# A change to a kernel

A Trainium2 kernel in raw Bass. Each change is traced through the code before it is run; then its result is given, and at the end why.

## The inputs

From the reference program:

~~~python
D_MODEL = 1024
BATCH = 1
SEQ = 512
DEPTH = 2
N_A_LAYERS = DEPTH // 2
N_B_LAYERS = DEPTH - N_A_LAYERS
EPS = 1e-5
N_MOD = 9
D_FF = 2816
FFN_HALF = 0.5
SSM_EXPAND = 2
D_INNER = SSM_EXPAND * D_MODEL
SSM_HEADDIM = 64
SSM_HEADS = D_INNER // SSM_HEADDIM
SSM_GROUPS = 8
SSM_STATE = 128
CONV_WIDTH = 4
CHUNK = 128
CONV_DIM = D_INNER + 2 * SSM_GROUPS * SSM_STATE
IN_PROJ_DIM = D_INNER + CONV_DIM + SSM_HEADS
ATT_HEADS = 16
KV_HEADS = 4
HEAD_DIM = 64
WINDOW = 128
kernel_name = "yoco_mamba2_swa_sink_macaron_adaln"
_drawn_inputs = setup_inputs
def setup_inputs(seed: int = 0) -> dict:
    key = jax.random.key(seed)
    ks = jax.random.split(key, 32)
    f32 = jnp.float32
    nrm = lambda k, shape, s: jax.random.normal(k, shape, f32) * s
    D = D_MODEL
    dt0 = jnp.exp(jax.random.uniform(ks[10], (N_A_LAYERS, SSM_HEADS), f32,
                                     np.log(1e-3), np.log(1e-1)))
    dt_bias = dt0 + jnp.log(-jnp.expm1(-dt0))
    return {
        "x": nrm(ks[0], (BATCH, SEQ, D), 1.0),
        "c": nrm(ks[1], (BATCH, D), 1.0),
        "ffn_norm_w": 1.0 + nrm(ks[2], (DEPTH, 2, D), 0.02),
        "ffn_w_gu": nrm(ks[3], (DEPTH, 2, D, 2 * D_FF), D ** -0.5),
        "ffn_w_down": nrm(ks[4], (DEPTH, 2, D_FF, D), D_FF ** -0.5),
        "mod_w": nrm(ks[5], (DEPTH, D, N_MOD * D), 0.5 * D ** -0.5),
        "mod_b": nrm(ks[6], (DEPTH, N_MOD * D), 0.02),
        "mix_norm_w": 1.0 + nrm(ks[7], (DEPTH, D), 0.02),
        "ssm_w_in": nrm(ks[8], (N_A_LAYERS, D, IN_PROJ_DIM), D ** -0.5),
        "ssm_conv_w": nrm(ks[9], (N_A_LAYERS, CONV_WIDTH, CONV_DIM), CONV_WIDTH ** -0.5),
        "ssm_conv_b": nrm(ks[11], (N_A_LAYERS, CONV_DIM), 0.02),
        "ssm_dt_bias": dt_bias,
        "ssm_a_log": jnp.log(jax.random.uniform(ks[12], (N_A_LAYERS, SSM_HEADS), f32, 1.0, 16.0)),
        "ssm_d": 1.0 + nrm(ks[13], (N_A_LAYERS, SSM_HEADS), 0.1),
        "ssm_norm_w": 1.0 + nrm(ks[14], (N_A_LAYERS, D_INNER), 0.02),
        "ssm_w_out": nrm(ks[15], (N_A_LAYERS, D_INNER, D), D_INNER ** -0.5),
        "kv_norm_w": 1.0 + nrm(ks[16], (D,), 0.02),
        "kv_mod_w": nrm(ks[17], (D, 2 * D), 0.5 * D ** -0.5),
        "kv_mod_b": nrm(ks[18], (2 * D,), 0.02),
        "w_kv": nrm(ks[19], (D, 2 * KV_HEADS * HEAD_DIM), D ** -0.5),
        "b_kv": nrm(ks[20], (2 * KV_HEADS * HEAD_DIM,), 0.02),
        "attn_w_q": nrm(ks[21], (N_B_LAYERS, D, ATT_HEADS * HEAD_DIM), D ** -0.5),
        "attn_b_q": nrm(ks[22], (N_B_LAYERS, ATT_HEADS * HEAD_DIM), 0.02),
        "attn_sinks": nrm(ks[23], (N_B_LAYERS, ATT_HEADS), 0.5),
        "attn_w_o": nrm(ks[24], (N_B_LAYERS, ATT_HEADS * HEAD_DIM, D), (ATT_HEADS * HEAD_DIM) ** -0.5),
        "attn_b_o": nrm(ks[25], (N_B_LAYERS, D), 0.02),
        "final_norm_w": 1.0 + nrm(ks[26], (D,), 0.02),
    }
def setup_inputs(seed=0):
    import zlib
    import numpy as np
    out = dict(_drawn_inputs(seed))
    spreads = {}
    factors = {'ffn_norm_w': 8.0,
     'mix_norm_w': 6.58,
     'ssm_conv_b': 21.217,
     'ssm_d': 200.0,
     'ssm_norm_w': 26.613,
     'kv_norm_w': 21.356,
     'kv_mod_b': 8.0,
     'b_kv': 64.0,
     'attn_b_q': 8.0,
     'attn_sinks': 200.0,
     'attn_b_o': 64.0,
     'final_norm_w': 23.397}
    for name, (base, spread) in spreads.items():
        noise = np.random.default_rng([zlib.crc32(name.encode()), seed]).standard_normal(out[name].shape)
        drawn = base * np.exp(spread * noise) if base else spread * noise
        out[name] = __import__('jax').numpy.asarray(drawn.astype(out[name].dtype))
    for name, factor in factors.items():
        out[name] = (out[name] * factor).astype(out[name].dtype)
    return out
~~~

## The kernel

This version passes the check below. Parts that the changes do not touch are left out, as marked.

~~~python
from contextlib import ExitStack
import concourse.bass as bass
from concourse import mybir
F32 = mybir.dt.float32
F32R = mybir.dt.float32r
ALU = mybir.AluOpType
ACT = mybir.ActivationFunctionType
AX = mybir.AxisListType
P = 128
D = 1024
T = 512
DT = D // P
# ... lines 13 to 15 left out
HEADS, GROUPS, HPG, HDIM = 32, 8, 4, 64
NCH = T // P
# ... lines 18 to 20 left out
RING = 4
ONE = 1
SLAB = 8 * P
GU_SLABS = 2 * FT
DOWN_SPJ = 3
FFN_SLABS = GU_SLABS + DOWN_SPJ * DT
IN_SLABS = 6 * GROUPS
OUT_SLABS = 2 * DT
# ... lines 29 to 32 left out
S_IN = S_FFN0 + FFN_SLABS
S_OUT = S_IN + IN_SLABS
S_FFN1 = S_OUT + OUT_SLABS
S_KV = S_FFN1 + FFN_SLABS
# ... lines 37 to 43 left out
NMOD = 20
# ... lines 45 to 56 left out
SSM_CONV = GROUPS * 4 * 5
# ... lines 58 to 61 left out
def trunk(nc, w_stream, w_mod, w_dt, x_in, c_in, cols_in, ssm_cols_in, ssm_rows_in, att_rows_in, out):
    ctx = ExitStack()
    with ctx:
        def sem(name):
            return ctx.enter_context(nc.semaphore(name))
        def sb(stack, name, shape, dt=F32):
            return stack.enter_context(nc.sbuf_tensor(name, shape, dt))
        ones = sb(ctx, "ones", [P, P])
# ... lines 70 to 72 left out
        mod = sb(ctx, "mod", [P, NMOD, DT])
# ... lines 74 to 78 left out
        h_hi = sb(ctx, "h_hi", [P, DT, T], F32R)
        h_lo = sb(ctx, "h_lo", [P, DT, T], F32R)
# ... lines 81 to 83 left out
        tmp = sb(ctx, "tmp", [P, 2, T])
        sumsq = sb(ctx, "sumsq", [P, T])
# ... lines 86 to 97 left out
        with ExitStack() as s:
            y_hi = sb(s, "y_hi", [P, 16, T], F32R)
            y_lo = sb(s, "y_lo", [P, 16, T], F32R)
            xs = sb(s, "xs", [P, 2, 2, T])
            bc = sb(s, "bc", [P, 2, 2, T])
            zs = sb(s, "zs", [P, 2, T])
            with ExitStack() as r:
                wdt = sb(r, "wdt", [P, DT, HEADS])
                wdt_hi = sb(r, "wdt_hi", [P, DT, HEADS], F32R)
                wdt_lo = sb(r, "wdt_lo", [P, DT, HEADS], F32R)
# ... lines 108 to 133 stand in the diff
            with ExitStack() as r:
                sb(r, "gap", [P, 2 * D])
                hkv_hi = sb(r, "hkv_hi", [P, DT, T], F32R)
                hkv_lo = sb(r, "hkv_lo", [P, DT, T], F32R)
            q_all = sb(s, "q_all", [P, DT, T])
            q_cur = sb(s, "q_cur", [P, 2, T])
            o_hi = sb(s, "o_hi", [P, DT, T], F32R)
# ... lines 141 to 150 left out
        bank = [ctx.enter_context(nc.psum_tensor(f"bank{i}", [P, T], F32)) for i in range(8)]
        raw_loaded = [sem(f"raw_loaded{i}") for i in range(RING)]
        w_hi, w_lo, slab_used = sem("w_hi"), sem("w_lo"), sem("slab_used")
        in_loaded, c_loaded, x_loaded = sem("in_loaded"), sem("c_loaded"), sem("x_loaded")
        ssm_loaded, att_loaded = sem("ssm_loaded"), sem("att_loaded")
        consts, c_ready = sem("consts"), sem("c_ready")
        mod_loaded = [sem("mod_loaded0"), sem("mod_loaded1")]
        first_loaded = [sem(f"first_loaded{i}") for i in range(8 * MOD_FIRST)]
        first_sq_ready = sem("first_sq_ready")
        mod_step, mod_col = sem("mod_step"), sem("mod_col")
        col_step = sem("col_step")
        half_done = sem("half_done")
        ss_step, sq_ready, x_ready, stat_done, rs_step = (
            sem("ss_step"), sem("sq_ready"), sem("x_ready"), sem("stat_done"), sem("rs_step"))
        t_ready, h_hi_ready, h_lo_ready = sem("t_ready"), sem("h_hi_ready"), sem("h_lo_ready")
        silu_done, a_ready, a_hi_ready, a_lo_ready = (
            sem("silu_done"), sem("a_ready"), sem("a_hi_ready"), sem("a_lo_ready"))
        out_ready, out_stored = sem("out_ready"), sem("out_stored")
# ... lines 169 to 172 left out
        def prep_hi(act, b4, l, width=SLAB):
            s = l % RING
            act.wait_ge(raw_loaded[s], 16 * (b4 + l // RING) + 16)
            act.wait_ge(slab_used, 4 * b4 + l + 1)
            nc.scalar.activation(w_hi_sb[:, s, 0:width], raw[:, s, 0:width], ACT.Copy).then_inc(w_hi, 1)
        def prep_lo(dve, b4, l, width=SLAB):
            s = l % RING
            dve.wait_ge(w_hi, 4 * b4 + l + 1)
            nc.vector.tensor_tensor(w_lo_sb[:, s, 0:width], raw[:, s, 0:width], w_hi_sb[:, s, 0:width],
                                    ALU.subtract).then_inc(w_lo, 1)
# ... lines 183 to 186 left out
        def use_slab(pe, b4, l, ps, m_hi, m_lo, k0=0, tiles=8, ktiles=8, ready=None):
            s = l % RING
            pe.wait_ge(w_lo, 4 * b4 + l + 1)
            for k in range(tiles):
                if ready is not None:
                    ready(k0 + k)
                w = slice(k * P, (k + 1) * P)
                mm = product3(ps, w_hi_sb[:, s, w], w_lo_sb[:, s, w], m_hi[:, k0 + k, :], m_lo[:, k0 + k, :],
                              k0 + k == 0, k0 + k == ktiles - 1)
            mm.then_inc(slab_used, 1)
        half = (slice(0, T // 2), slice(T // 2, T))
        h_before = (0, 8, 24, 40, 56, 64, 80)
        def x_before(st):
            return 9 * (st - 1)
        def rs_before(st):
            return 4 * st - 2 if st else 0
        def use_pair_half(pe, b4, l, banks, m_hi, m_lo, hf, ready=None):
            for k in range(8):
# ... lines 205 to 207 left out
                for q in range(2):
# ... lines 209 to 211 left out
                    mm = product3(banks[q][:, half[hf]], w_hi_sb[:, s, w], w_lo_sb[:, s, w],
# ... lines 213 to 215 left out
        def use_pair(pe, b4, l, banks, m_hi, m_lo, ready=None):
# ... lines 217 to 357 left out
        def project_scalar(act, n0, spj, st, last=False):
# ... lines 359 to 374 left out
        def project_vector(dve, n0, spj, gate, st, last=False, mod0=None):
# ... lines 376 to 441 left out
        def ffn_scalar(act, k, n0, st, mod0=None, halved=False, last=False):
            def turn(i, v, part, first=False):
                b4 = n0 // 4 + i
# ... lines 445 to 466 left out
        def ffn_vector(dve, k, n0, g, st, mod0, cols_before, halved=False, last=False):
            def turn(i, v, part, first=False):
                b4 = n0 // 4 + i
# ... lines 470 to 478 left out
                def leave(u):
                    f = 2 * i + u
                    dve.wait_ge(silu_done, FT * k + f + 1)
                    dve.wait_ge(slab_used, RING + 4 * b4 + 2 * u + 2)
                    dve.wait_ge(a_lo_ready, ONE + FT * k + f)
                    nc.vector.tensor_tensor(tmp[:, 1, :], tmp[:, 0, :], bank[2 * u + 1][:, :],
                                            ALU.mult).then_inc(a_ready, 1)
                    dve.wait_ge(a_hi_ready, FT * k + f + 1)
                    nc.vector.tensor_tensor(a_lo[:, f, :], tmp[:, 1, :], a_hi[:, f, :],
                                            ALU.subtract).then_inc(a_lo_ready, 1)
# ... lines 489 to 499 left out
                if part == 1:
                    mod_collect(dve, v)
            ffn_turns(dve, mod0, turn, halved)
            dve.wait_ge(mod_col, g + 1)
            nc.vector.tensor_scalar(gate_col[:, :], mod[:, g, :], 0.5, None, ALU.mult).then_inc(col_step, 1)
            dve.wait_ge(col_step, cols_before + 1)
            project_vector(dve, n0 + GU_SLABS, DOWN_SPJ, lambda j: gate_col[:, j:j + 1], st, last, down_mod(mod0))
        wdt_split, dtp_done, soft_act, soft_dve, dec_done = (
            sem("wdt_split"), sem("dtp_done"), sem("soft_act"), sem("soft_dve"), sem("dec_done"))
# ... lines 509 to 553 stand in the diff
            ready = lambda j: pe.wait_ge(h_lo_ready, h_before[1] + j + 1)
            use_pair_half(pe, n4, 0, bank[0:2], h_hi, h_lo, 0, ready)
            stat_tensor(pe, 1, 1)
            use_pair_half(pe, n4, 2, bank[2:4], h_hi, h_lo, 0)
            use_pair_half(pe, n4, 0, bank[0:2], h_hi, h_lo, 1, ready)
            pe.wait_ge(wdt_split, 2)
            for k in range(DT):
                mm = product3(bank[4][0:HEADS, :], wdt_hi[:, k, :], wdt_lo[:, k, :], h_hi[:, k, :], h_lo[:, k, :],
                              k == 0, k == DT - 1)
            mm.then_inc(dtp_done, 1)
            pe.wait_ge(soft_act, 1)
            pe.wait_ge(ssm_consts, 6)
            for c in range(NCH):
                mm = nc.tensor.transpose(bank[5][:, c * HEADS:(c + 1) * HEADS], rstd[0:HEADS, chunk[c]],
# ... lines 568 to 620 stand in the diff
            return v[:, g, t, tap:tap + 1]
        def conv_tile(pp, t):
            return xs[:, pp, t, :] if t < 2 else bc[:, pp, t - 2, :]
        def conv_scalar(act, g, pp, t, used, ps):
            act.wait_ge(slab_used, used)
            nc.scalar.activation(conv_tile(pp, t), ps, ACT.Identity, bias=conv_cols(g, t, 4),
                                 scale=conv_cols(g, t, 3)).then_inc(conv_init, 1)
        def conv_vector(dve, g, pp, t, ps):
            y = conv_tile(pp, t)
            dve.wait_ge(conv_init, 4 * g + t + 1)
            for back in range(1, 4):
                if back > 1:
                    dve.wait_ge(conv_step, 3 * (4 * g + t) + back - 1)
                nc.vector.scalar_tensor_tensor(y[:, back:], ps[:, 0:T - back], conv_cols(g, t, 3 - back),
                                               y[:, back:], ALU.mult, ALU.add).then_inc(conv_step, 1)
        def silu_tiles(act, g, pp, tiles):
# ... lines 637 to 642 stand in the diff
            nc.scalar.activation(wdt_hi[:, :, :], wdt[:, :, :], ACT.Copy).then_inc(wdt_split, 1)
            conv_scalar(act, 0, 0, 0, RING + S_IN + 1, bank[0][:, :])
            conv_scalar(act, 0, 0, 1, RING + S_IN + 2, bank[1][:, :])
            prep_hi(act, n4, 4)
            prep_hi(act, n4, 5)
            act.wait_ge(dtp_done, 1)
            nc.scalar.activation(rstd[0:HEADS, :], bank[4][0:HEADS, :], ACT.Copy).then_inc(soft_act, 1)
            act.wait_ge(soft_dve, 2)
            nc.scalar.activation(soft[:, 2, :], soft[:, 1, :], ACT.Exp).then_inc(soft_act, 1)
# ... lines 652 to 683 stand in the diff
                        z_copy(s - 1)
# ... lines 685 to 701 stand in the diff
                nc.scalar.activation(rstd[:, :], bank[7][:, :], ACT.Ln, bias=eps[:, 0:1],
                                     scale=1.0 / (2 * P)).then_inc(grs_step, 1)
                act.wait_ge(grs_step, 2 * g + 1)
                nc.scalar.activation(rstd[:, :], rstd[:, :], ACT.Exp, scale=-0.5).then_inc(grs_step, 1)
# ... lines 706 to 722 stand in the diff
                    square_half(act, 2, 0)
        def ssm_vector(dve):
            n4 = S_IN // 4
            dve.wait_ge(ssm_loaded, 48)
            step = [0]
            def link(ins):
                step[0] += 1
                ins.then_inc(soft_dve, 1)
                dve.wait_ge(soft_dve, step[0])
            dve.wait_ge(wdt_split, 1)
            nc.vector.tensor_tensor(wdt_lo[:, :, :], wdt[:, :, :], wdt_hi[:, :, :], ALU.subtract).then_inc(wdt_split, 1)
# ... lines 734 to 739 left out
            bias = ssm_rows[:, 0:HEADS].unsqueeze(1).broadcast_to([P, NCH, HEADS])
# ... lines 741 to 747 left out
            link(nc.vector.tensor_tensor(sv, e, na, ALU.mult))
            link(nc.vector.tensor_tensor(s2, sv, sv, ALU.mult))
            link(nc.vector.tensor_scalar(na, s2, 1.0 / 17, None, ALU.mult))
            for odd in (15, 13, 11, 9, 7, 5, 3):
                link(nc.vector.scalar_tensor_tensor(na, na, 1.0 / odd, s2, ALU.add, ALU.mult))
            link(nc.vector.scalar_tensor_tensor(na, na, 1.0, sv, ALU.add, ALU.mult))
            link(nc.vector.tensor_scalar(v, v, 0.0, None, ALU.max))
            link(nc.vector.scalar_tensor_tensor(dtv, na, 2.0, v, ALU.mult, ALU.add))
            dve.wait_ge(soft_act, 3)
            ea = ssm_rows[:, HEADS:2 * HEADS].unsqueeze(1).broadcast_to([P, NCH, HEADS])
# ... lines 758 to 872 stand in the diff
                    update_half(dve, bank[1], mod[:, M_GMA, j:j + 1], 0)
        k_ready, v_ready = sem("k_ready"), sem("v_ready")
        def kv_tensor(pe):
            n4 = S_KV // 4
            ready = lambda j: pe.wait_ge(h_lo_ready, h_before[3] + j + 1)
            for hf in range(2):
                use_pair_half(pe, n4, 0, bank[0:2], hkv_hi, hkv_lo, hf, ready)
                if hf == 0:
                    stat_tensor(pe, 3, 1)
                    pe.wait_ge(w_lo, 4 * n4 + 4)
                for c in range(2 * hf, 2 * hf + 2):
                    o = slice((c - 2 * hf) * 2 * P, (c - 2 * hf + 1) * 2 * P)
                    for k in range(DT):
                        w = slice(k * P, (k + 1) * P)
                        mm = product3(bank[2 + hf][:, o], hkv_hi[:, k, chunk[c]], hkv_lo[:, k, chunk[c]],
                                      w_hi_sb[:, 2:4, w], w_lo_sb[:, 2:4, w], k == 0, k == DT - 1)
            mm.then_inc(slab_used, 2)
        def kv_scalar(act):
            n4 = S_KV // 4
            norm_scalar(act, 4, M_SH1B, h_hi)
            for l in range(2):
                act.wait_ge(slab_used, RING + S_KV + l + 1)
                b = COLS["b_k"][0] + l
                nc.scalar.activation(k_all[:, l, :], bank[l][:, :], ACT.Identity, bias=cols[:, b:b + 1]).then_inc(k_ready, 1)
            prep_hi(act, n4, 4)
            prep_hi(act, n4, 5)
        def kv_vector(dve):
            n4 = S_KV // 4
# ... lines 901 to 905 left out
            dve.wait_ge(slab_used, RING + S_KV + 4)
            for l in range(2):
                nc.vector.tensor_tensor(v_all[:, 2 * l:2 * l + 2, :], bank[2 + l][:, :].rearrange("p (c d) -> p c d", c=2),
                                        att_rows[:, 0:KV * HDIM].unsqueeze(1).broadcast_to([P, 2, KV * HDIM]),
                                        ALU.add).then_inc(v_ready, 1)
        att_consts, bq_ready, q_ready, gb_step = sem("att_consts"), sem("bq_ready"), sem("q_ready"), sem("gb_step")
        pad_ready, q_cur_ready, scored = sem("pad_ready"), sem("q_cur_ready"), sem("scored")
# ... lines 913 to 916 left out
        def att_tensor(pe):
            ready = lambda j: pe.wait_ge(h_lo_ready, h_before[5] + j + 1)
# ... lines 919 to 927 left out
            def scores(kt, n):
# ... lines 929 to 935 left out
                for ab in range(2):
                    for b in range(2):
                        q0 = (2 * half + b) * P
                        mm = nc.tensor.matmul(bank[2 * half + ab][:, b * 2 * P:(b + 1) * 2 * P],
# ... lines 940 to 942 left out
            def turn(kt, n):
                half = n % 2
                pe.wait_ge(normed, 8 * kt + n + 1)
                for ab in range(2):
                    for b in range(2):
                        for part in range(2):
                            if half == 0 and b == 0 and part == 0:
                                continue
                            mm = nc.tensor.transpose(bank[4 + ab][:, (2 * b + part) * P:(2 * b + part + 1) * P],
# ... lines 952 to 1231 left out
        def _(dve):
# ... lines 1233 to 1264 left out
            for hf in range(2):
                dve.wait_ge(rs_step, rs_before(6) + 2 * hf + 2)
                for j in range(DT):
                    nc.vector.scalar_tensor_tensor(x[:, j, half[hf]], x[:, j, half[hf]], cols[:, w + j:w + j + 1],
                                                   rstd[:, half[hf]], ALU.mult, ALU.mult).then_inc(out_ready, 1)
                    if hf == 0 and j == 3:
                        dve.wait_ge(slab_used, RING + SLABS)
                        update_half(dve, bank[7], gate, 1)
        @block.tensor
        def _(pe):
            pe.wait_ge(slab_used, RING)
            for j in range(DT):
                pe.wait_ge(first_sq_ready, j + 1)
                mm = nc.tensor.matmul(bank[6][:, :], ones[:, :], first_sq[:, j, :], start=(j == 0), stop=(j == DT - 1))
            mm.then_inc(stat_done, 1)
# ... lines 1280 to 1287 left out
def lay_out(i):
# ... lines 1289 to 1304 left out
    z, xbc = tiles(w_in[:, :DIN]), tiles(w_in[:, DIN:DIN + DIN + 2 * GROUPS * P])
    def group_order(t, g):
        return [t[2 * g], t[2 * g + 1], t[16 + g], t[24 + g]]
    order = group_order(xbc, 0)
    for g in range(GROUPS):
        order += [z[2 * g], z[2 * g + 1]]
# ... lines 1311 to 1317 stand in the diff
        ffn(0, 0) + [np.stack(order), w_out.reshape(OUT_SLABS, P, SLAB)] + ffn(0, 1) + [tiles(i["w_kv"])] + ffn(1, 0)
        + [tiles(i["attn_w_q"][0][:, feats]), tiles(i["attn_w_o"][0][feats])] + ffn(1, 1))
    mods = np.concatenate([i["mod_w"][0], i["kv_mod_w"], i["mod_w"][1]], 1)
    w_mod = np.ascontiguousarray(mods.T).reshape(NMOD * DT, P, D)
    mod_b = np.concatenate([i["mod_b"][0], i["kv_mod_b"], i["mod_b"][1]])
    w_dt = np.ascontiguousarray(w_in[:, -HEADS:].reshape(DT, P, HEADS).transpose(1, 0, 2)).reshape(P, DT * HEADS)
    cols = np.concatenate([columns(v) for v in (
        mod_b, i["ffn_norm_w"][0, 0], i["ffn_norm_w"][0, 1], i["ffn_norm_w"][1, 0], i["ffn_norm_w"][1, 1],
        i["mix_norm_w"][0], i["mix_norm_w"][1], i["kv_norm_w"], i["final_norm_w"], i["attn_b_o"][0],
        i["attn_b_q"][0][feats], i["b_kv"][:KV * HDIM])], 1)
    taps = np.concatenate([i["ssm_conv_w"][0], i["ssm_conv_b"]], 0).reshape(5, 32, P)
    taps = np.stack([np.stack(group_order(taps.transpose(1, 2, 0), g)) for g in range(GROUPS)])
    ssm_cols = np.concatenate([taps.transpose(2, 0, 1, 3).reshape(P, SSM_CONV),
# ... lines 1331 to 1349 left out
~~~

## The check

Each version is built for the chip and then run in the instruction-level simulator with its race detector on. The run must end, and the outputs must be finite and agree with the reference within bounds. A version can fail by a data race, a semaphore race, a deadlock, NaN or inf, wrong values, a read of memory that it has not written, or a refusal by the build. The simulator fills memory that was never written with NaN and refuses most reads of bytes that still belong to an earlier tile.

## Change 1, to the kernel above

~~~diff
--- before.py
+++ after.py
@@ -108,26 +108,22 @@
                 ssm_rows = sb(r, "ssm_rows", [P, NROWS_S])
                 soft = sb(r, "soft", [P, 5, NCH * HEADS])
                 after = sb(r, "after", [P, P])
-            ta_hi = sb(s, "ta_hi", [P, HPG, P], F32R)
-            ta_lo = sb(s, "ta_lo", [P, HPG, P], F32R)
-            el = sb(s, "el", [P, HPG, P])
             x_pad = sb(s, "x_pad", [P, 2, 2, P])
-            state = sb(s, "state", [P, 2, 2, P])
+            el = sb(s, "el", [P, 2, HPG, P])
+            state = sb(s, "state", [P, 2, P])
+            sums = sb(s, "sums", [P, NCH, HPG, P])
+            decays = sb(s, "decays", [P, NCH - 1, 2, P])
             gm_t = sb(s, "gm_t", [P, P])
             b_tok = sb(s, "b_tok", [P, P])
             x_dec = sb(s, "x_dec", [P, HPG, HDIM])
-            after_r = sb(s, "after_r", [P, P], F32R)
-            ones_r = sb(s, "ones_r", [P, P], F32R)
             upto = sb(s, "upto", [P, P])
             ident = sb(s, "ident", [P, P])
             dt_tok = sb(s, "dt_tok", [P, NCH, HEADS])
             a_tok = sb(s, "a_tok", [P, NCH, HEADS])
             dd_tok = sb(s, "dd_tok", [P, NCH, HEADS])
-            a_hi_tok = sb(s, "a_hi_tok", [P, NCH, HEADS], F32R)
-            a_lo_tok = sb(s, "a_lo_tok", [P, NCH, HEADS], F32R)
+            acs = sb(s, "acs", [P, NCH * HEADS])
+            cd_all = sb(s, "cd_all", [P, NCH * HEADS])
             ssm_cols = sb(s, "ssm_cols", [P, NSSM])
-            chunk_dec = sb(s, "chunk_dec", [P, HPG])
-            ee = sumsq[:, :].rearrange("p (h l) -> p h l", h=HPG)
         with ExitStack() as s:
             k_all = sb(s, "k_all", [P, 2, T])
             v_all = sb(s, "v_all", [P, NCH, KV * HDIM])
@@ -509,45 +505,47 @@
         ssm_consts = sem("ssm_consts")
         z_read, conv_init, conv_step = sem("z_read"), sem("conv_init"), sem("conv_step")
         silu_x, silu_z = sem("silu_x"), sem("silu_z")
-        ta_ready, turned, seg_ready, sum_ready = sem("ta_ready"), sem("turned"), sem("seg_ready"), sem("sum_ready")
-        el_ready, ee_ready = sem("el_ready"), sem("ee_ready")
-        cd_ready = sem("cd_ready")
+        acs_ready, sums_turned, rows_ready, rows_stored = (
+            sem("acs_ready"), sem("sums_turned"), sem("rows_ready"), sem("rows_stored"))
+        ends_ready, ends_spread, cd_ready = sem("ends_ready"), sem("ends_spread"), sem("cd_ready")
+        sums_loaded, decays_loaded = sem("sums_loaded"), sem("decays_loaded")
+        turned, fall_ready, el_ready, xd_ready = sem("turned"), sem("fall_ready"), sem("el_ready"), sem("xd_ready")
         g_ready, mixed, y_done, st_done, state_ready = (
             sem("g_ready"), sem("mixed"), sem("y_done"), sem("st_done"), sem("state_ready"))
-        gate_step, gsq_ready, gstat_done, grs_step = (
-            sem("gate_step"), sem("gsq_ready"), sem("gstat_done"), sem("grs_step"))
+        state_step, y_step = sem("state_step"), sem("y_step")
+        gate_ready, gsq_ready, gsum_ready, gstat_done, grs_step = (
+            sem("gate_ready"), sem("gsq_ready"), sem("gsum_ready"), sem("gstat_done"), sem("grs_step"))
         yn_ready, y_hi_ready, y_lo_ready = sem("yn_ready"), sem("y_hi_ready"), sem("y_lo_ready")
         cb = bank[4][:, 3 * P:4 * P]
         chunk = [slice(c * P, (c + 1) * P) for c in range(NCH)]
+        last_group = GROUPS - 1
+        sums_rows = nc.dram_tensor("sums_rows", (NCH, GROUPS, HPG * P), F32, kind="Internal").ap()
+        decay_rows = nc.dram_tensor("decay_rows", (NCH, GROUPS, 2, 2, P), F32, kind="Internal").ap()
+        def y_bank(c, t=None):
+            v = bank[2 + c // 2][:, :].rearrange("p (c t l) -> p c t l", c=2, t=2)[:, c % 2, :, :]
+            return v if t is None else v[:, t, :]
         def scan_a_tensor(pe, g, pp, c):
             if c == 0:
                 pe.wait_ge(silu_x, 4 * g + 4)
             for i in range(2):
                 nc.tensor.transpose(bank[4][:, i * P:(i + 1) * P], xs[:, pp, i, chunk[c]], ident[:, :])
-            nc.tensor.transpose(bank[4][:, 2 * P:3 * P], bc[:, pp, 0, chunk[c]], ident[:, :])
+            if c < NCH - 1:
+                nc.tensor.transpose(bank[4][:, 2 * P:3 * P], bc[:, pp, 0, chunk[c]], ident[:, :])
             nc.tensor.matmul(cb, bc[:, pp, 0, chunk[c]], bc[:, pp, 1, chunk[c]], start=True, stop=True).then_inc(turned, 1)
-            pe.wait_ge(ta_ready, 4 * g + c + 1)
-            for n, (tri, ready) in enumerate(((after_r, seg_ready), (ones_r, sum_ready))):
-                for part in (ta_hi, ta_lo):
-                    mm = nc.tensor.matmul(bank[5 + n][:, :], tri[:, :], part[:, :, :].rearrange("p h l -> p (h l)"),
-                                          start=(part is ta_hi), stop=(part is ta_lo))
-                mm.then_inc(ready, 1)
-        def scan_b_tensor(pe, g, c):
+        def scan_b_tensor(pe, g, pp, c):
             pe.wait_ge(mixed, 4 * g + c + 1)
             if c:
                 pe.wait_ge(state_ready, 3 * g + c)
+                for pair in range(2):
+                    nc.tensor.matmul(bank[5][:, chunk[pair]], state[:, pair, :], bc[:, pp, 1, chunk[c]],
+                                     start=True, stop=True)
             for pair in range(2):
-                ps = bank[2 + pair][:, chunk[c]]
                 for r in range(2):
-                    mm = nc.tensor.matmul(ps, x_pad[:, r, pair, :], el[:, 2 * pair + r, :],
-                                          start=(r == 0), stop=(c == 0 and r == 1))
-                if c:
-                    for r in range(2):
-                        mm = nc.tensor.matmul(ps, state[:, r, pair, :], ee[:, 2 * pair + r, :],
-                                              start=False, stop=(r == 1))
+                    mm = nc.tensor.matmul(y_bank(c, pair), x_pad[:, r, pair, :], el[:, c % 2, 2 * pair + r, :],
+                                          start=(r == 0), stop=(r == 1))
             mm.then_inc(y_done, 1)
             if c < NCH - 1:
-                nc.tensor.matmul(bank[7][:, 0:HPG * HDIM], b_tok[:, :], x_dec[:, :, :].rearrange("p h d -> p (h d)"),
+                nc.tensor.matmul(bank[6][:, 0:HPG * HDIM], b_tok[:, :], x_dec[:, :, :].rearrange("p h d -> p (h d)"),
                                  start=True, stop=True).then_inc(st_done, 1)
         def ssm_tensor(pe):
             n4 = S_IN // 4
@@ -568,53 +566,70 @@
                                          ident[0:HEADS, 0:HEADS])
             mm.then_inc(dtp_done, 1)
             use_pair_half(pe, n4, 2, bank[2:4], h_hi, h_lo, 1)
-            pe.wait_ge(soft_dve, SOFT_A + 1)
-            nc.tensor.matmul(bank[5][:, 0:NCH * HEADS], after[:, :], a_tok[:, :, :].rearrange("p c h -> p (c h)"),
-                             start=True, stop=True).then_inc(dec_done, 1)
-            def group(i, pp, last=False):
-                g = 2 * i + pp
-                b4 = n4 + 1 + 3 * i
-                def slab(s):
-                    if s < 2:
+            def sum_decays(k):
+                if k == 4:
+                    pe.wait_ge(soft_dve, SOFT_A + 1)
+                    a = a_tok[:, :, :].rearrange("p c h -> p (c h)")
+                    nc.tensor.matmul(bank[5][:, 0:NCH * HEADS], after[:, :], a, start=True, stop=True)
+                    nc.tensor.matmul(bank[6][:, 0:NCH * HEADS], upto[:, :], a, start=True, stop=True).then_inc(dec_done, 1)
+            def turn_sums(k):
+                if k == 1:
+                    pe.wait_ge(acs_ready, 1)
+                    nc.tensor.transpose(bank[6][:, P:2 * P], acs[:, :], ident[:, :]).then_inc(sums_turned, 1)
+                if k == 7:
+                    pe.wait_ge(ends_ready, 1)
+                    nc.tensor.matmul(bank[6][:, 2 * P:3 * P], ones[:, :], gm_t[:, :], start=True,
+                                     stop=True).then_inc(ends_spread, 1)
+            def group(g):
+                pp = g % 2
+                last = g == last_group
+                def slab(s, ready=None):
+                    if g == 0 and s < 2:
+                        pe.wait_ge(conv_step, 3 * (s + 1))
+                    elif s < 2:
                         pe.wait_ge(conv_step, 3 * (4 * g + 3 + s))
                     elif s < 4:
                         pe.wait_ge(z_read, 2 * g + s - 1)
                     else:
                         pe.wait_ge(conv_step, 3 * (4 * g + 1 + s))
-                    use_slab(pe, b4, 6 * pp + s, bank[s % 2][:, :], h_hi, h_lo)
-                slab(0)
+                    use_slab(pe, n4 + 1, 6 * g + s, bank[s % 2][:, :], h_hi, h_lo, ready=ready)
+                slab(0, sum_decays if g == 0 else None)
+                if g == 0:
+                    slab(1, turn_sums)
                 scan_a_tensor(pe, g, pp, 0)
-                slab(1)
+                if g:
+                    slab(1)
                 for c in range(NCH):
                     if c and not last:
                         slab(c + 1)
                     if c in (1, 2) and last:
                         pe.wait_ge(z_read, 2 * g + c)
                         pe.wait_ge(y_lo_ready, ONE + 8)
-                        use_slab(pe, b4, 6 * pp + c + 1, bank[c - 1][:, :], y_hi, y_lo, 0, 8, 16)
-                    scan_b_tensor(pe, g, c)
+                        use_slab(pe, S_OUT // 4, c - 1, bank[c - 1][:, :], y_hi, y_lo, 0, 8, 16)
+                    scan_b_tensor(pe, g, pp, c)
                     if c < NCH - 1:
                         scan_a_tensor(pe, g, pp, c + 1)
                 if not last:
                     slab(5)
-                for t in range(2):
-                    pe.wait_ge(gsq_ready, 2 * g + t + 1)
-                    mm = nc.tensor.matmul(bank[7][:, :], ones[:, :], zs[:, t, :], start=(t == 0), stop=(t == 1))
-                mm.then_inc(gstat_done, 1)
-            with pe.Fori(0, GROUPS // 2 - 1) as i:
-                group(i, 0)
-                group(i, 1)
-            group(GROUPS // 2 - 1, 0)
-            group(GROUPS // 2 - 1, 1, last=True)
-            for j in range(2):
-                use_slab(pe, S_OUT // 4, 2 + j, bank[j][:, :], y_hi, y_lo, 8, 8, 16,
+                else:
+                    use_slab(pe, S_OUT // 4, 2, bank[4][:, :], y_hi, y_lo, 0, 8, 16)
+                pe.wait_ge(gsum_ready, g + 1)
+                nc.tensor.matmul(bank[7][:, :], ones[:, :], zs[:, 0, :], start=True, stop=True).then_inc(gstat_done, 1)
+                if last:
+                    use_slab(pe, S_OUT // 4, 3, bank[6][:, :], y_hi, y_lo, 0, 8, 16)
+            for g in range(GROUPS):
+                group(g)
+            for j in range(4):
+                use_slab(pe, S_OUT // 4, 4 + j, out_bank(j), y_hi, y_lo, 8, 8, 16,
                          lambda f: pe.wait_ge(y_lo_ready, ONE + f + 1))
-            for j in range(2, DT - 1):
-                pe.wait_ge(x_ready, x_before(2) + j - 1)
+            for j in range(4, DT - 1):
+                pe.wait_ge(x_ready, x_before(2) + (j - 3 if j < 6 else j - 1))
                 for part in range(2):
-                    use_slab(pe, S_OUT // 4, 2 * j + part, bank[j % 2][:, :], y_hi, y_lo, 8 * part, 8, 16)
+                    use_slab(pe, S_OUT // 4, 2 * j + part, out_bank(j), y_hi, y_lo, 8 * part, 8, 16)
             pe.wait_ge(x_ready, x_before(2) + DT - 2)
             last_tile_tensor(pe, S_OUT + 2 * (DT - 1), 2, (bank[1], bank[7]), y_hi, y_lo, 16, 2, 7)
+        def out_bank(j):
+            return bank[(0, 1, 4, 6)[j] if j < 4 else j % 2][:, :]
         SOFT_A = 17
         def conv_cols(g, t, tap):
             v = ssm_cols[:, 0:SSM_CONV].rearrange("p (g t k) -> p g t k", g=GROUPS, t=4)
@@ -637,6 +652,14 @@
             for t in tiles:
                 act.wait_ge(conv_step, 3 * (4 * g + t + 1))
                 nc.scalar.activation(conv_tile(pp, t), conv_tile(pp, t), ACT.Silu).then_inc(silu_x, 1)
+        def load_sums(act, g):
+            act.dma_start(sums[:, :, :, :].rearrange("p c h l -> p c (h l)"),
+                          sums_rows[:, g, :].partition_broadcast(P)).then_inc(sums_loaded, 16)
+        def load_decays(act, g):
+            for r in range(2):
+                for c in range(1, NCH):
+                    act.dma_start(decays[r * HDIM:(r + 1) * HDIM, c - 1, :, :],
+                                  decay_rows[c, g, :, r, :].partition_broadcast(HDIM)).then_inc(decays_loaded, 16)
         def ssm_scalar(act):
             n4 = S_IN // 4
             act.wait_ge(ssm_loaded, 48)
@@ -652,32 +675,53 @@
             nc.scalar.activation(ssm_rows[:, HEADS:2 * HEADS], ssm_rows[:, HEADS:2 * HEADS], ACT.Exp).then_inc(soft_act, 1)
             conv_scalar(act, 0, 0, 2, RING + S_IN + 3, bank[2][:, :])
             conv_scalar(act, 0, 0, 3, RING + S_IN + 4, bank[3][:, :])
-            silu_tiles(act, 0, 0, range(4))
             act.wait_ge(dec_done, 1)
-            nc.scalar.activation(a_hi_tok[:, :, :], a_tok[:, :, :], ACT.Copy)
-            nc.scalar.activation(after_r[:, :], after[:, :], ACT.Copy)
-            nc.scalar.activation(ones_r[:, :], ones[:, :], ACT.Copy)
             nc.scalar.activation(dd_tok[:, :, :].rearrange("p c h -> p (c h)"), bank[5][:, 0:NCH * HEADS],
                                  ACT.Exp).then_inc(soft_act, 1)
-            def group(i, pp, last=False):
-                g = 2 * i + pp
-                b4 = n4 + 1 + 3 * i
-                used = RING + 4 * b4 + 6 * pp
+            act.wait_ge(sums_turned, 1)
+            nc.scalar.activation(tmp[:, 1, 0:P], bank[6][:, P:2 * P], ACT.Copy).then_inc(rows_ready, 1)
+            nc.scalar.activation(tmp[:, 1, P:2 * P], bank[6][:, P:2 * P], ACT.Exp).then_inc(rows_ready, 1)
+            act.wait_ge(rows_ready, 2)
+            act.dma_start(sums_rows.rearrange("c g (h l) -> (c g h) l", h=HPG), tmp[:, 1, 0:P]).then_inc(rows_stored, 16)
+            act.dma_start(decay_rows.rearrange("c g q r l -> (c g q r) l"), tmp[:, 1, P:2 * P]).then_inc(rows_stored, 16)
+            silu_tiles(act, 0, 0, range(4))
+            act.wait_ge(rows_stored, 32)
+            load_sums(act, 0)
+            load_decays(act, 0)
+            def group(g):
+                pp = g % 2
+                last = g == last_group
+                l0 = 4 + 6 * g
+                used = RING + S_IN + l0
                 def z_copy(t):
                     act.wait_ge(slab_used, used + t + 1)
                     if t == 0:
                         act.wait_ge(gstat_done, ONE + g)
                     nc.scalar.activation(zs[:, t, :], bank[t][:, :], ACT.Copy).then_inc(z_read, 1)
                 def scan(c):
-                    act.wait_ge(seg_ready, 4 * g + c + 1)
-                    nc.scalar.activation(el[:, :, :].rearrange("p h l -> p (h l)"), bank[5][:, :],
-                                         ACT.Exp).then_inc(el_ready, 1)
-                    act.wait_ge(sum_ready, 4 * g + c + 1)
-                    nc.scalar.activation(sumsq[:, :], bank[6][:, :],
-                                         ACT.Exp).then_inc(ee_ready, 1)
+                    u = 4 * g + c
+                    if u > 1:
+                        act.wait_ge(y_done, u - 1)
+                    act.wait_ge(sums_loaded, 16 * (g + 1))
+                    for h in range(HPG):
+                        k = c * HEADS + HPG * g + h
+                        op = nc.scalar.activation(el[:, c % 2, h, :], sums[:, c, h, :], ACT.Relu, bias=acs[:, k:k + 1],
+                                                  scale=-1.0)
+                    op.then_inc(fall_ready, 1)
+                    act.wait_ge(fall_ready, u + 1)
+                    nc.scalar.activation(el[:, c % 2, :, :], el[:, c % 2, :, :], ACT.Exp, scale=-1.0).then_inc(el_ready, 1)
+                def skip():
+                    act.wait_ge(y_lo_ready, ONE + 2 * g)
+                    act.wait_ge(silu_x, 4 * g + 2)
+                    if g == 0:
+                        act.wait_ge(ends_ready, 1)
+                    for t in range(2):
+                        k = SSM_CONV + 2 * g + t
+                        nc.scalar.activation(tmp[:, t, :], xs[:, pp, t, :], ACT.Copy,
+                                             scale=ssm_cols[:, k:k + 1]).then_inc(xd_ready, 1)
                 for s in range(6):
-                    if 1 < s < (4 if last else 6):
-                        prep_hi(act, b4, 6 * pp + s + 2)
+                    if 1 < s < 6:
+                        prep_hi(act, n4, l0 + s + 2)
                     if not last and s >= 3:
                         conv_scalar(act, g + 1, 1 - pp, s - 3, used + s, bank[(s - 3) % 2][:, :])
                     if 1 <= s <= 2:
@@ -685,17 +729,21 @@
                     if 1 <= s <= 4:
                         scan(s - 1)
                     if s == 1:
-                        prep_hi(act, b4, 6 * pp + 2)
-                        prep_hi(act, b4, 6 * pp + 3)
+                        prep_hi(act, n4, l0 + 2)
+                        prep_hi(act, n4, l0 + 3)
+                        skip()
+                if not last:
+                    act.wait_ge(el_ready, 4 * g + 4)
+                    load_sums(act, g + 1)
                 for t in range(2):
                     act.wait_ge(z_read, 2 * g + t + 1)
                     nc.scalar.activation(zs[:, t, :], zs[:, t, :], ACT.Silu).then_inc(silu_z, 1)
                 if not last:
                     silu_tiles(act, g + 1, 1 - pp, range(2))
-                for t in range(2):
-                    act.wait_ge(gate_step, 4 * g + 2 * t + 2)
-                    nc.scalar.activation(zs[:, t, :], tmp[:, t, :], ACT.Square).then_inc(gsq_ready, 1)
+                act.wait_ge(gate_ready, g + 1)
+                nc.scalar.activation(zs[:, :, :], tmp[:, :, :], ACT.Square).then_inc(gsq_ready, 1)
                 if not last:
+                    load_decays(act, g + 1)
                     conv_scalar(act, g + 1, 1 - pp, 3, used + 6, bank[1][:, :])
                     silu_tiles(act, g + 1, 1 - pp, range(2, 4))
                 act.wait_ge(gstat_done, ONE + g + 1)
@@ -706,17 +754,11 @@
                 for t in range(2):
                     act.wait_ge(yn_ready, 2 * g + t + 1)
                     nc.scalar.activation(y_hi[:, 2 * g + t, :], tmp[:, t, :], ACT.Copy).then_inc(y_hi_ready, 1)
-            with act.Fori(0, GROUPS // 2 - 1) as i:
-                group(i, 0)
-                group(i, 1)
-            group(GROUPS // 2 - 1, 0)
-            group(GROUPS // 2 - 1, 1, last=True)
+            for g in range(GROUPS):
+                group(g)
             for j in range(DT):
-                if j < 2:
-                    prep_hi(act, S_OUT // 4, 4 + j)
-                else:
-                    prep_hi(act, S_OUT // 4, 2 * j + 2)
-                    prep_hi(act, S_OUT // 4, 2 * j + 3)
+                for l in ((6 + j,) if j < 4 else (2 * j + 2, 2 * j + 3)):
+                    prep_hi(act, S_OUT // 4, l)
                 if j < DT - 1:
                     square(act, 2, j)
                 else:
@@ -758,115 +800,115 @@
             nc.vector.scalar_tensor_tensor(a_tok[:, :, :], dt_tok[:, :, :], -1.0, ea, ALU.mult, ALU.mult).then_inc(soft_dve, 1)
             dve.wait_ge(soft_dve, SOFT_A + 1)
             conv_vector(dve, 0, 0, 2, bank[2])
+            dve.wait_ge(dec_done, 1)
+            nc.vector.tensor_copy(acs[:, :], bank[6][:, 0:NCH * HEADS]).then_inc(acs_ready, 1)
             conv_vector(dve, 0, 0, 3, bank[3])
             dve.wait_ge(soft_act, 4)
-            nc.vector.tensor_tensor(a_lo_tok[:, :, :], a_tok[:, :, :], a_hi_tok[:, :, :], ALU.subtract).then_inc(soft_dve, 1)
             nc.vector.tensor_tensor(dd_tok[:, :, :], dd_tok[:, :, :], dt_tok[:, :, :], ALU.mult).then_inc(soft_dve, 1)
             nc.vector.memset(x_pad[:, :, :, :], 0.0).then_inc(soft_dve, 1)
-            nc.vector.memset(state[:, :, :, :], 0.0).then_inc(soft_dve, 1)
-            dve.wait_ge(soft_dve, SOFT_A + 5)
             dve.wait_ge(ssm_consts, 6)
+            dve.wait_ge(rows_ready, 2)
+            nc.vector.tensor_scalar(gm_t[:, :], ident[:, :], tmp[:, 1, 2 * P - 1:2 * P], None,
+                                    ALU.mult).then_inc(ends_ready, 1)
+            dve.wait_ge(ends_spread, 1)
+            nc.vector.tensor_copy(cd_all[:, :], bank[6][:, 2 * P:3 * P]).then_inc(cd_ready, 1)
+            dve.wait_ge(soft_dve, SOFT_A + 3)
+            dve.wait_ge(cd_ready, 1)
             def by_head(tok, c, g):
                 return tok[:, c, :].rearrange("p (g h) -> p g h", h=HPG)[:, g, :]
-            def decays(g, c):
-                u = upto[:, :].unsqueeze(1).broadcast_to([P, HPG, P])
-                for ta, tok in ((ta_hi, a_hi_tok), (ta_lo, a_lo_tok)):
-                    a = by_head(tok, c, g).unsqueeze(2).broadcast_to([P, HPG, P])
-                    op = nc.vector.tensor_tensor(ta[:, :, :], u, a, ALU.mult)
-                op.then_inc(ta_ready, 1)
-            def group(i, pp, last=False):
-                g = 2 * i + pp
-                b4 = n4 + 1 + 3 * i
+            def group(g):
+                pp = g % 2
+                last = g == last_group
+                l0 = 4 + 6 * g
                 def mix(c):
                     dve.wait_ge(turned, 4 * g + c + 1)
                     xt = bank[4][:, 0:2 * P].rearrange("p (q r d) -> p q r d", q=2, r=2)
                     dt = by_head(dt_tok, c, g).rearrange("p (q r) -> p q r", q=2)
+                    nc.vector.tensor_tensor(gm_t[:, :], cb, upto[:, :], ALU.mult).then_inc(g_ready, 1)
                     for r in range(2):
                         nc.vector.tensor_tensor(x_pad[:, r, :, r * HDIM:(r + 1) * HDIM], xt[:, :, r, :],
                                                 dt[:, :, r].unsqueeze(2).broadcast_to([P, 2, HDIM]), ALU.mult)
-                    dd = by_head(dd_tok, c, g).unsqueeze(2).broadcast_to([P, HPG, HDIM])
-                    nc.vector.tensor_tensor(x_dec[:, :, :], bank[4][:, 0:2 * P].rearrange("p (h d) -> p h d", h=HPG), dd,
-                                            ALU.mult)
-                    nc.vector.tensor_copy(b_tok[:, :], bank[4][:, 2 * P:3 * P])
-                    nc.vector.tensor_tensor(gm_t[:, :], cb, upto[:, :], ALU.mult).then_inc(g_ready, 1)
+                    if c < NCH - 1:
+                        dd = by_head(dd_tok, c, g).unsqueeze(2).broadcast_to([P, HPG, HDIM])
+                        nc.vector.tensor_tensor(x_dec[:, :, :], bank[4][:, 0:2 * P].rearrange("p (h d) -> p h d", h=HPG),
+                                                dd, ALU.mult)
+                        nc.vector.tensor_copy(b_tok[:, :], bank[4][:, 2 * P:3 * P])
                     dve.wait_ge(g_ready, 4 * g + c + 1)
                     dve.wait_ge(el_ready, 4 * g + c + 1)
-                    nc.vector.tensor_tensor(el[:, :, :], el[:, :, :], gm_t[:, :].unsqueeze(1).broadcast_to([P, HPG, P]),
-                                            ALU.mult)
-                    dve.wait_ge(ee_ready, 4 * g + c + 1)
-                    nc.vector.tensor_copy(chunk_dec[:, :], ee[:, :, P - 1]).then_inc(cd_ready, 1)
-                    dve.wait_ge(cd_ready, 4 * g + c + 1)
-                    nc.vector.tensor_tensor(ee[:, :, :], ee[:, :, :],
-                                            bc[:, pp, 1, chunk[c]].unsqueeze(1).broadcast_to([P, HPG, P]),
+                    e = el[:, c % 2, :, :]
+                    nc.vector.tensor_tensor(e, e, gm_t[:, :].unsqueeze(1).broadcast_to([P, HPG, P]),
                                             ALU.mult).then_inc(mixed, 1)
                 def carry(c):
-                    dve.wait_ge(st_done, 3 * g + c + 1)
-                    dve.wait_ge(mixed, 4 * g + c + 1)
-                    for h in range(HPG):
-                        r = h % 2
-                        cur = state[:, r, h // 2, r * HDIM:(r + 1) * HDIM]
-                        new = bank[7][:, h * HDIM:(h + 1) * HDIM]
-                        if c == 0:
-                            last_op = nc.vector.tensor_copy(cur, new)
-                        else:
-                            last_op = nc.vector.scalar_tensor_tensor(cur, cur, chunk_dec[:, h:h + 1], new,
-                                                                     ALU.mult, ALU.add)
-                    last_op.then_inc(state_ready, 1)
+                    new = bank[6][:, 0:HPG * HDIM]
+                    flat = state[:, :, :].rearrange("p q n -> p (q n)")
+                    if c:
+                        cd = cd_all[:, c * HEADS + HPG * g:c * HEADS + HPG * (g + 1)].unsqueeze(2)
+                        heads = flat.rearrange("p (h d) -> p h d", h=HPG)
+                        dve.wait_ge(y_done, 4 * g + c + 1)
+                        nc.vector.tensor_tensor(heads, heads, cd.broadcast_to([P, HPG, HDIM]),
+                                                ALU.mult).then_inc(state_step, 1)
+                        dve.wait_ge(state_step, 2 * g + c)
+                        dve.wait_ge(st_done, 3 * g + c + 1)
+                        nc.vector.tensor_tensor(flat, flat, new, ALU.add).then_inc(state_ready, 1)
+                    else:
+                        dve.wait_ge(st_done, 3 * g + 1)
+                        nc.vector.tensor_copy(flat, new).then_inc(state_ready, 1)
                     dve.wait_ge(state_ready, 3 * g + c + 1)
+                def gather(c):
+                    t = tmp[:, :, chunk[c]]
+                    if c == 0:
+                        dve.wait_ge(xd_ready, 2 * g + 2)
+                    dve.wait_ge(y_done, 4 * g + c + 1)
+                    nc.vector.tensor_tensor(t, t, y_bank(c), ALU.add).then_inc(y_step, 1)
+                    if c:
+                        d = decays[:, c - 1, :, :]
+                        dve.wait_ge(decays_loaded, 96 * (g + 1))
+                        nc.vector.tensor_tensor(d, d, bank[5][:, 0:2 * P].rearrange("p (q l) -> p q l", q=2),
+                                                ALU.mult).then_inc(y_step, 1)
+                        dve.wait_ge(y_step, 10 * g + 3 * c)
+                        nc.vector.tensor_tensor(t, t, d, ALU.add).then_inc(y_step, 1)
                 for s in range(6):
-                    if 1 < s < (4 if last else 6):
-                        prep_lo(dve, b4, 6 * pp + s + 2)
+                    if 1 < s < 6:
+                        prep_lo(dve, n4, l0 + s + 2)
                     if not last and s >= 3:
                         conv_vector(dve, g + 1, 1 - pp, s - 3, bank[(s - 3) % 2])
                     if 2 <= s <= 4:
                         carry(s - 2)
+                        gather(s - 2)
                     if 1 <= s <= 4:
                         mix(s - 1)
-                    if 1 <= s <= 3:
-                        decays(g, s)
                     if s == 1:
-                        prep_lo(dve, b4, 6 * pp + 2)
-                        prep_lo(dve, b4, 6 * pp + 3)
-                dve.wait_ge(y_done, 4 * g + NCH)
+                        prep_lo(dve, n4, l0 + 2)
+                        prep_lo(dve, n4, l0 + 3)
+                gather(NCH - 1)
                 dve.wait_ge(silu_z, 2 * g + 2)
-                dve.wait_ge(y_lo_ready, ONE + 2 * g)
-                for t in range(2):
-                    nc.vector.scalar_tensor_tensor(tmp[:, t, :], xs[:, pp, t, :],
-                                                   ssm_cols[:, bass.ds(2 * g + (SSM_CONV + t), 1)],
-                                                   bank[2 + t][:, :], ALU.mult, ALU.add).then_inc(gate_step, 1)
-                    dve.wait_ge(gate_step, 4 * g + 2 * t + 1)
-                    nc.vector.tensor_tensor(tmp[:, t, :], tmp[:, t, :], zs[:, t, :], ALU.mult).then_inc(gate_step, 1)
+                dve.wait_ge(y_step, 10 * g + 10)
+                nc.vector.tensor_tensor(tmp[:, :, :], tmp[:, :, :], zs[:, :, :], ALU.mult).then_inc(gate_ready, 1)
                 if not last:
                     conv_vector(dve, g + 1, 1 - pp, 3, bank[1])
-                    decays(g + 1, 0)
+                dve.wait_ge(gsq_ready, g + 1)
+                nc.vector.tensor_tensor(zs[:, 0, :], zs[:, 0, :], zs[:, 1, :], ALU.add).then_inc(gsum_ready, 1)
                 dve.wait_ge(grs_step, 2 * g + 2)
+                dve.wait_ge(gate_ready, g + 1)
                 for t in range(2):
-                    dve.wait_ge(gate_step, 4 * g + 2 * t + 2)
-                    nc.vector.scalar_tensor_tensor(tmp[:, t, :], tmp[:, t, :],
-                                                   ssm_cols[:, bass.ds(2 * g + (SSM_CONV + 16 + t), 1)],
+                    k = SSM_CONV + 16 + 2 * g + t
+                    nc.vector.scalar_tensor_tensor(tmp[:, t, :], tmp[:, t, :], ssm_cols[:, k:k + 1],
                                                    rstd[:, :], ALU.mult, ALU.mult).then_inc(yn_ready, 1)
                 for t in range(2):
                     dve.wait_ge(y_hi_ready, 2 * g + t + 1)
                     nc.vector.tensor_tensor(y_lo[:, 2 * g + t, :], tmp[:, t, :], y_hi[:, 2 * g + t, :],
                                             ALU.subtract).then_inc(y_lo_ready, 1)
-            decays(0, 0)
-            with dve.Fori(0, GROUPS // 2 - 1) as i:
-                group(i, 0)
-                group(i, 1)
-            group(GROUPS // 2 - 1, 0)
-            group(GROUPS // 2 - 1, 1, last=True)
+            for g in range(GROUPS):
+                group(g)
             dve.wait_ge(y_lo_ready, ONE + 16)
             clear_sum(dve)
             for j in range(DT):
-                if j < 2:
-                    prep_lo(dve, S_OUT // 4, 4 + j)
-                else:
-                    prep_lo(dve, S_OUT // 4, 2 * j + 2)
-                    prep_lo(dve, S_OUT // 4, 2 * j + 3)
+                for l in ((6 + j,) if j < 4 else (2 * j + 2, 2 * j + 3)):
+                    prep_lo(dve, S_OUT // 4, l)
                 add_square(dve, 2, j)
                 if j < DT - 1:
-                    dve.wait_ge(slab_used, RING + S_OUT + (3 + j if j < 2 else 2 * j + 2))
-                    nc.vector.scalar_tensor_tensor(x[:, j, :], bank[j % 2][:, :], mod[:, M_GMA, j:j + 1], x[:, j, :],
+                    dve.wait_ge(slab_used, RING + S_OUT + (5 + j if j < 4 else 2 * j + 2))
+                    nc.vector.scalar_tensor_tensor(x[:, j, :], out_bank(j), mod[:, M_GMA, j:j + 1], x[:, j, :],
                                                    ALU.mult, ALU.add).then_inc(x_ready, 1)
                 else:
                     dve.wait_ge(half_done, 2)
@@ -1311,7 +1353,7 @@
         if g < GROUPS - 1:
             order += group_order(xbc, g + 1)
     w_out = cut(tiles(i["ssm_w_out"][0]), 2)
-    w_out = w_out[[0, 2, 1, 3] + list(range(4, OUT_SLABS))]
+    w_out = w_out[[0, 2, 4, 6, 1, 3, 5, 7] + list(range(8, OUT_SLABS))]
     heads = [8 * kt + 4 * ab + tt for kt in range(2) for tt in range(4) for ab in range(2)]
     feats = np.concatenate([np.arange(HDIM) + h * HDIM for h in heads])
     stream = np.concatenate(
~~~

### Trace

1. The hunks, in order.
   - Buffers: `ta_*`, `*_r`, `a_hi_tok`, `a_lo_tok`, `chunk_dec` go. `el` is doubled, `state` is halved, and `sums`, `decays`, `acs`, `cd_all` are new.
   - Some semaphores go and others are new. DRAM `sums_rows` and `decay_rows` are new. `y_bank` puts chunks 0,1 in bank 2 and 2,3 in bank 3.
   - Tensor: the carried term goes to bank 5, the chunk state to bank 6, decay sums are folded into slabs 0 and 1, and output tiles 0..3 use banks 0,1,4,6.
   - Scalar: row staging in `tmp`, the DRAM round trip, Relu/Exp for `el`, and `skip`.
   - Vector: `acs`, `cd_all`, `carry`, `gather`, one gate multiply. Host: `w_out` order.

2. Space and aliasing. The inner stack `r` closes before `x_pad`, so the new buffers lie over `wdt`, `ssm_rows`, `soft`, `after`. These take 3072 bytes, `ssm_rows`, 2560 and 512. `x_pad` covers `wdt` and `wdt_hi`; its memset follows `soft_act` 4, hence `dec_done`, hence the dt product. `el` covers `wdt_lo`, `ssm_rows`, `soft` and the start of `after`; scalar first writes it after `dec_done`, which follows `soft_dve` SOFT_A+1. `state` may cover `after`, whose only shown reader precedes `dec_done`. Growth is about 7 KiB; the total and the size of `ssm_rows` rest on left-out lines.

3. Does the prologue cycle? Slab 0 waits `conv_step` 3, slab 1 waits 6. Vector's tiles 0 and 1 must precede the printed tiles 2 and 3. In slab 0, k=4 needs `soft_dve` SOFT_A+1, which needs nothing from that slab. `dec_done` frees `acs`; slab 1 at k=1 needs `acs_ready`; scalar then stages rows; k=7 needs `ends_ready`, after `rows_ready` 2. Each link points backward, so no cycle forms here.

4. PSUM bank 6 in the prologue: tensor writes columns 0:128, vector copies them, and only after `acs_ready` does tensor transpose into 128:256. Scalar reads those, and tensor writes 256:384 after `ends_ready`, itself behind `rows_ready` 2. Vector reads the spread after `ends_spread`. No two engines meet in the bank.

5. Values. `acs` is upto.T times a, the inclusive sum. Transposed partition c*32+4g+h matches `(c g h) l` and `(c g q r) l`. `Relu(acs[s]-sums[l])` followed by `Exp(scale=-1)` gives exp(acs[l]-acs[s]) for s<=l; the remainder is masked by `gm_t`. The diagonal times `ones` spreads chunk-end decays over all partitions. `carry(1)` computes state*cd_1+new_1. `decays` on partitions r*64.. matches the row order (r d) of `state[:, pair, :]`. The arithmetic is the same scan.

6. DRAM trip. Both stores signal `rows_stored`, and scalar waits the full 32 before loading; the Trainium skill says only the full increment proves landing. `sums` for g+1 is loaded after `el_ready` 4g+4, when the Relu reads are finished. `decays` for g+1 is loaded after `gate_ready` g+1, which follows `y_step` 10g+10. Six loads give 96, and `gather` waits 96(g+1). `tmp` is rewritten by `skip` after `rows_stored` 32 and, at g=0, `ends_ready` 1.

7. Can bank 5 be overwritten while `gather` reads it? Tensor writes chunk c+1 after `mixed` 4g+c+2. Vector at s=c+2 runs `carry(c)`, `gather(c)`, then `mix(c+1)`. `gather(c)` also waits `y_step` 10g+3c: 3, 6, 9 for c=1,2,3 in group 0, as 1 plus 3 per chunk. The same order covers banks 2, 3 and 6. Across groups, `gather(3)` precedes the next `mix(0)`.

8. `mix` now increments `g_ready` on the first operation, leaving `x_pad`, `x_dec`, `b_tok` without their own increment. Does tensor see them? It waits `mixed`, raised by a later vector operation; the vector queue is strict FIFO and an operation starts only once the pipe has emptied, unless it is one with no held condition. The in-place multiply reads `el` and `gm_t`, independent of those outputs, and has the same start quadrant, so start order is not itself a fence. However the one pipeline retires operations in order, and the increment comes on the last. The Trainium skill's stale-read warning concerns a dependent next operation, and `gm_t` has its wait.

9. `el` slots: scalar at u waits `y_done` u-1, so chunk u-2 is consumed; at u=2 that is 1, at u=31 it is 30. `x_pad` is rewritten by `mix(c)` after `gather(c-1)` waits `y_done` 4g+c; `x_dec` and `b_tok` after `carry(c-1)` waits `st_done`. `state` is scaled only after `y_done` 4g+c+1, added after `state_step` 2g+c, then published.

10. A middle group, g=3, l0=22: slab 2 needs z_read 7; slabs 4,5 need tiles 0,1 of group 4; the following slab 0 needs tile 2. Scalar's s=5 prepares l0+7 after slab s=3, which tensor does before `scan_b(2)`. `skip` needs `y_lo_ready` ONE+6 from group 2, already behind scalar. `gate_ready`, `gsq_ready`, `gsum_ready`, `gstat_done` advance one per group; `zs` is refilled after `gstat_done`. No wait there looks ahead.

11. Last group, l0=46: preparations reach S_OUT slab 5. Slabs 0..3 go to banks 0,1,4,6. Bank 4's last reader is `mix(3)`, before `mixed`; bank 6's is `carry(2)`, earlier still. `use_slab` needs only `y_lo` tiles 0..7. Later, j=4 waits x_ready +1, j=5 waits +2, j=6 waits +5, the last tile +6: the banks are free. Preparations run 6..9, then pairs to 17. The host order [0,2,4,6,1,3,5,7] fits.

12. Operand rules: each new vector operation has at most one PSUM input; `Copy` with a per-partition scale, and `Relu` with a bias, are forms ACTIVATE takes. No DMA touches PSUM and all new partition starts are 0 or 64.

13. No fault is found. The riskiest access is `bank[5]` rewritten beside `gather`, closed by `pe.wait_ge(mixed, 4 * g + c + 1)`. What remains open is the unseen space total and what other scopes place over the moved buffers. The forecast is a pass.

Verdict before the run: it passes the check (chance of passing: 77 in 100).

### Result

The version passed the check.

## Why change 1 passed

A near version produced NaN or inf:

~~~text
NonfiniteError: dt.float32@sums_set:[[2048, 128], [1, 128]]_acted has 5971 nonfinite elements, 36.444091796875%
~~~

From that version to this one (the hunks that bear on the fault; 3 others are left out):

~~~diff
--- before.py
+++ after.py
@@ -680,6 +680,6 @@
                                  ACT.Exp).then_inc(soft_act, 1)
             act.wait_ge(sums_turned, 1)
-            nc.scalar.activation(tmp[:, 1, 0:P], bank[6][:, P:2 * P], ACT.Copy, scale=-1.0).then_inc(rows_ready, 1)
-            nc.scalar.activation(tmp[:, 1, P:2 * P], bank[6][:, P:2 * P], ACT.Exp, scale=-1.0).then_inc(rows_ready, 1)
+            nc.scalar.activation(tmp[:, 1, 0:P], bank[6][:, P:2 * P], ACT.Copy).then_inc(rows_ready, 1)
+            nc.scalar.activation(tmp[:, 1, P:2 * P], bank[6][:, P:2 * P], ACT.Exp).then_inc(rows_ready, 1)
             act.wait_ge(rows_ready, 2)
             act.dma_start(sums_rows.rearrange("c g (h l) -> (c g h) l", h=HPG), tmp[:, 1, 0:P]).then_inc(rows_stored, 16)
@@ -706,6 +706,9 @@
                     for h in range(HPG):
                         k = c * HEADS + HPG * g + h
-                        op = nc.scalar.activation(el[:, c % 2, h, :], sums[:, c, h, :], ACT.Exp, bias=nacs[:, k:k + 1])
-                    op.then_inc(el_ready, 1)
+                        op = nc.scalar.activation(el[:, c % 2, h, :], sums[:, c, h, :], ACT.Relu, bias=acs[:, k:k + 1],
+                                                  scale=-1.0)
+                    op.then_inc(fall_ready, 1)
+                    act.wait_ge(fall_ready, u + 1)
+                    nc.scalar.activation(el[:, c % 2, :, :], el[:, c % 2, :, :], ACT.Exp, scale=-1.0).then_inc(el_ready, 1)
                 def skip():
                     act.wait_ge(y_lo_ready, ONE + 2 * g)
@@ -799,5 +802,5 @@
             conv_vector(dve, 0, 0, 2, bank[2])
             dve.wait_ge(dec_done, 1)
-            nc.vector.tensor_scalar(nacs[:, :], bank[6][:, 0:NCH * HEADS], -1.0, None, ALU.mult).then_inc(nacs_ready, 1)
+            nc.vector.tensor_copy(acs[:, :], bank[6][:, 0:NCH * HEADS]).then_inc(acs_ready, 1)
             conv_vector(dve, 0, 0, 3, bank[3])
             dve.wait_ge(soft_act, 4)
@@ -834,6 +837,6 @@
                     dve.wait_ge(el_ready, 4 * g + c + 1)
                     e = el[:, c % 2, :, :]
-                    nc.vector.scalar_tensor_tensor(e, e, 1.0, gm_t[:, :].unsqueeze(1).broadcast_to([P, HPG, P]),
-                                                   ALU.min, ALU.mult).then_inc(mixed, 1)
+                    nc.vector.tensor_tensor(e, e, gm_t[:, :].unsqueeze(1).broadcast_to([P, HPG, P]),
+                                            ALU.mult).then_inc(mixed, 1)
                 def carry(c):
                     new = bank[6][:, 0:HPG * HDIM]
~~~

The delicate place is the decay matrix `el`. `a_tok` is dt times -1 times an exponential, so it is negative, and its running sum `acs` falls along a chunk. For token l at or after s, acs[l]-acs[s] is at most 0. For l before s it is positive, and the causal mask `upto` removes those entries only later, through `gm_t`.

The near version took `ACT.Exp` of that raw difference and clamped afterwards with `ALU.min`, on the vector engine. The message names the activation result read from `sums`: 5971 of 128 × 128 = 16384 elements, 36.44%, were nonfinite. That fits within the 8128 entries with l before s. Row step 2048 is the 4 × 4 × 128 of `sums`, so one head's call failed, most likely by overflow to inf. The rule is the checker's: NaN or inf in an activation result fails, even if a later instruction would mask it.

Here `ACT.Relu, bias=acs[:, k:k + 1]` with `scale=-1.0` forms max(acs[s]-acs[l], 0) first. `ACT.Exp, scale=-1.0` then sees only nonpositive arguments, so its results cannot exceed 1. On the kept side the clamp changes nothing. `act.wait_ge(fall_ready, u + 1)` orders the in-place Exp behind the Relu. What the chip would make of the near version was not run.

The trace in hindsight. The forecast was right. Step 5 came nearest: it derived exp(acs[l]-acs[s]) for s<=l, but of the other side it said only "the remainder is masked by `gm_t`". It did not ask whether those entries stay finite before the mask, which is where the near version failed, and step 13 named `bank[5]` as the riskiest access instead. Recounted: growth 17408 - 10256 = 7152 bytes, `y_step` waits 3, 6 and 9, l0 = 22 and 46, preparations 6 to 17. Step 8's "retires operations in order" rests on the vector queue being strict FIFO. Step 2 left the space total and the lines out of sight open; the result settles that the build accepts it and that the simulator met no fault there, not what a chip does.

To carry over. When a decay matrix is rebuilt as the exponential of a difference of running sums, check the sign on the masked side: where it is positive and the exponential can overflow, a clamp or mask must come before the exponential, since a later clamp or mask does not keep the intermediate finite.
